# A change to a kernel

A Trainium2 kernel in Tile for eight cores. Each change is traced through the code before it is run; then its result is given, and at the end why.

## The inputs

From the reference program:

~~~python
D_MODEL = 1024
BATCH = 1
SEQ = 1024
DEPTH = 1
N_BRANCH = 4
MIX = D_MODEL // 4
ML_HEADS = 4
ML_DH = MIX // ML_HEADS
ML_CHUNK = 64
GLA_HEADS = 4
GLA_DH = MIX // GLA_HEADS
GLA_RANK = 16
GLA_TAU = 16.0
GLA_CHUNK = 16
CONF_WIDTH = 31
SC_WIDTH = 3
FFN_WIDTH = 3
FFN_HIDDEN = ((8 * D_MODEL // 3 + 255) // 256) * 256
EPS = 1e-6
IN_SPLITS = (
    ("ml_q", MIX), ("ml_k", MIX), ("ml_v", MIX), ("ml_o", MIX),
    ("ml_i", ML_HEADS), ("ml_f", ML_HEADS),
    ("gla_q", MIX), ("gla_k", MIX), ("gla_v", MIX), ("gla_r", MIX), ("gla_a", GLA_RANK),
    ("conf", 2 * MIX),
    ("sc", 3 * MIX),
    ("gate", N_BRANCH * D_MODEL),
)
IN_WIDTH = sum(w for _, w in IN_SPLITS)
kernel_name = "hybrid_gated_mlstm_gla_conformer_shortconv_block"
_drawn_inputs = setup_float32
def setup_float32(seed: int = 0) -> dict:
    key = jax.random.key(0)
    keys = list(jax.random.split(key, 40))
    def nrm(shape, scale):
        return jax.random.normal(keys.pop(), shape, jnp.float32) * scale
    L = DEPTH
    D = D_MODEL
    return {
        "x": nrm((BATCH, SEQ, D), 1.0),
        "c": nrm((BATCH, D), 1.0),
        "ada_w": nrm((L, D, 6 * D), 0.5 * D ** -0.5),
        "ada_b": nrm((L, 6 * D), 0.02),
        "tm_pre_g": 1.0 + nrm((L, D), 0.05),
        "tm_post_g": 1.0 + nrm((L, D), 0.05),
        "cm_pre_g": 1.0 + nrm((L, D), 0.05),
        "cm_post_g": 1.0 + nrm((L, D), 0.05),
        "w_in": nrm((L, D, IN_WIDTH), D ** -0.5),
        "ml_i_bias": nrm((L, ML_HEADS), 0.1),
        "ml_f_bias": 3.0 + nrm((L, ML_HEADS), 0.5),
        "ml_norm_g": 1.0 + nrm((L, MIX), 0.05),
        "w_ml_out": nrm((L, MIX, D), MIX ** -0.5),
        "gla_w_a2": nrm((L, GLA_RANK, MIX), GLA_RANK ** -0.5),
        "gla_a_bias": nrm((L, MIX), 0.1),
        "gla_norm_g": 1.0 + nrm((L, MIX), 0.05),
        "w_gla_out": nrm((L, MIX, D), MIX ** -0.5),
        "conf_dw_w": nrm((L, CONF_WIDTH, MIX), CONF_WIDTH ** -0.5),
        "conf_dw_b": nrm((L, MIX), 0.02),
        "conf_ln_g": 1.0 + nrm((L, MIX), 0.05),
        "conf_ln_b": nrm((L, MIX), 0.02),
        "w_conf_out": nrm((L, MIX, D), MIX ** -0.5),
        "conf_out_b": nrm((L, D), 0.02),
        "sc_dw_w": nrm((L, SC_WIDTH, MIX), SC_WIDTH ** -0.5),
        "w_sc_out": nrm((L, MIX, D), MIX ** -0.5),
        "merge_gate_b": nrm((L, N_BRANCH * D), 0.02),
        "w_o": nrm((L, D, D), D ** -0.5),
        "ffn_w_up": nrm((L, D, 2 * FFN_HIDDEN), D ** -0.5),
        "ffn_dw_w": nrm((L, FFN_WIDTH, 2 * FFN_HIDDEN), FFN_WIDTH ** -0.5),
        "ffn_w_down": nrm((L, FFN_HIDDEN, D), FFN_HIDDEN ** -0.5),
    }
def setup_float32(seed=0):
    import zlib
    import numpy as np
    out = dict(_drawn_inputs(seed))
    spreads = {}
    factors = {'tm_post_g': 3.828,
     'cm_pre_g': 2.903,
     'cm_post_g': 3.894,
     'ml_i_bias': 64.0,
     'ml_norm_g': 8.0,
     'gla_a_bias': 8.0,
     'gla_norm_g': 8.0,
     'conf_dw_b': 8.0,
     'conf_ln_g': 8.0,
     'conf_ln_b': 40.845,
     'conf_out_b': 29.215,
     'merge_gate_b': 8.0}
    for name, (base, spread) in spreads.items():
        noise = np.random.default_rng([zlib.crc32(name.encode()), seed]).standard_normal(out[name].shape)
        drawn = base * np.exp(spread * noise) if base else spread * noise
        out[name] = __import__('jax').numpy.asarray(drawn.astype(out[name].dtype))
    for name, factor in factors.items():
        out[name] = (out[name] * factor).astype(out[name].dtype)
    return out
def setup_inputs():
    return {k: jnp.asarray(v).astype(jnp.bfloat16) for k, v in setup_float32(0).items()}
~~~

## The kernel

This version passes the check below. Parts that the changes do not touch are left out, as marked.

~~~python
import numpy as np
import ml_dtypes
import concourse.bass as bass
import concourse.tile as tile
from concourse import mybir
from concourse import replica_groups as rgm
from concourse.libnrt import PhysicalAddress
BF = mybir.dt.bfloat16
F = mybir.dt.float32
I16 = mybir.dt.int16
A = mybir.ActivationFunctionType
O = mybir.AluOpType
X = mybir.AxisListType.X
ds = bass.ds
G8 = [list(range(8))]
EPS = 1e-6
NEG = -1e30
HW = 352
def input_shard_spec():
    return {
        "c": (None, ("core_a", "core_b", "hbm")),
        "ada_w": (None, ("core_a", "core_b", "hbm"), None),
    }
# ... lines 24 to 44 left out
def kernel(tc, ins, outs):
    nc = tc.nc
    V, S, P, T = nc.vector, nc.scalar, nc.gpsimd, nc.tensor
# ... lines 48 to 54 left out
    with tc.sbuf_pool(name="sb", bufs=1) as sb, tc.sbuf_pool(name="rot", bufs=2) as rot, \
            tc.psum_pool(name="ps", bufs=1) as ps:
        def psum(shape, dt, tag, bufs, name):
            return ps.tile(shape, dt, tag=tag, bufs=bufs, name=name)
        def mm(shape, name, dt=F):
            return psum(shape, dt, "mm", 4, name)
        def sm(shape, name, dt=F):
            return psum(shape, dt, "sm", 4, name)
        def t_(shape, dt, name, **k):
            return sb.tile(shape, dt, name=name, **k)
        live = []
        cap_now = [3.3]
        def ld(out, in_, cost=0.0, q=None, cap=None):
            cap = cap or cap_now[0]
            d = (q or nc.sync).dma_start(out=out, in_=in_)
            if cost:
                tot = 0.0
                for prev, c_ in reversed(live):
                    tot += c_
                    if tot >= cap:
                        tc.add_manual_dep(d.ins, prev.ins.name,
# ... lines 76 to 80 left out
        def v128(name):
            return ins[name][0, :].rearrange("(r c) -> r c", c=128)
# ... lines 83 to 88 left out
        xh = [t_([128, 4, 1024], BF, f"x_sb{h}", tag=f"bigA{h}") for h in range(2)]
# ... lines 90 to 106 left out
        cob = t_([128, 1024], BF, "cob")
        x_own = t_([128, 1024], BF, "x_own")
        ada_r = t_([128, 4096], BF, "ada_r", tag="w_up_s")
        ident, ones, negm = cb[:, 0, :], cb[:, 1, :], cb[:, 2, :]
        ndexp, ones4, d4 = cf[:, 0:512], cf[:, 512:640], cf[:, 640:644]
        oneh, ngm, nj0 = co[:, 0:8], co[:, 8:16], co[:, 16:24]
        def load_x(q):
            for tt in (2 * q, 2 * q + 1):
                ld(xh[tt // 4][:, tt % 4, :], x_d[:, tt, :], 0.8)
        def load_w1(j):
            ld(w1[j][:], w_in[:, :, ds(offs[j], 128)], 1.5)
        def load_wg(b):
            for k in (0, 4):
                ld(wg[b][:, k:k + 4], w_in[:, k:k + 4, ds(pid * 128 + 3352 + 1024 * b, 128)], 0.75)
# ... lines 121 to 126 left out
        def row(r0, n, src):
            ld(R3[r0:r0 + n, :], src)
# ... lines 129 to 159 left out
        epsh = t_([128, 8], F, "epsh")
        epsc = t_([128, 1], F, "epsc")
        cbias = t_([128, 2], F, "cbias")
        nz = t_([4, 128], F, "nz")
# ... lines 164 to 167 left out
        pay = t_([128, 140], F, "pay")
        sA = t_([128, 8, 128], BF, "sA")
        sB = t_([128, 8, 128], BF, "sB")
        sC = t_([128, 8, 160], BF, "sC")
        rA = t_([128, 8, 128], BF, "rA")
        rB = t_([128, 8, 128], BF, "rB")
        rC = t_([128, 8, 160], BF, "rC")
        V.memset(warm_in[:], 0.0)
        V.memset(R2[:], 0.0)
        V.memset(cob[:], 0.0)
        V.memset(on1[:], 1.0)
        V.memset(epsh[:], -0.5)
        V.memset(epsc[:], EPS)
        V.memset(cbias[:, 0:1], EPS)
        V.memset(cbias[:, 1:2], float(np.log(0.5)))
# ... lines 183 to 188 left out
        V.memset(pay[:, 139:140], 0.0)
        V.memset(sC[:, 0, 0:32], 0.0)
        keep = tc.keep_in_program_order
        keep(S.preload_act_table_set("natural_log_exp_and_others"))
        def a2a(dst, src, pat="R p S f -> S p R f"):
            with tc.collective(replica_groups=G8, shared_outs=[dst], sems=1) as cc:
                inc = cc.remote_dma_broadcast_einops(dst, src, remote_sem=cc.sems[0], rearrange=pat)
                cc.wait_inc(cc.sems[0], inc, acquire=[dst])
        def ag(dst, src):
            with tc.collective(replica_groups=G8, shared_outs=[dst], sems=1) as cc:
                inc = cc.remote_dma_broadcast_einops(dst, src, remote_sem=cc.sems[0], repeat="R p f -> S p R f")
                cc.wait_inc(cc.sems[0], inc, acquire=[dst])
        ET = mybir.EngineType
        with tc.manual_schedule(engines={ET.PE, ET.Activation, ET.DVE, ET.Pool}):
            ce = t_([128, 4], F, "ce")
            S.activation(ce[:, 0:1], c_sb[:], A.Exp, scale=-1.0)
            V.tensor_scalar(out=ce[:, 1:2], in0=ce[:, 0:1], scalar1=1.0, scalar2=None, op0=O.add)
            V.reciprocal(ce[:, 2:3], ce[:, 1:2])
            cs = t_([128, 1], BF, "cs")
            V.tensor_tensor(out=cs[:], in0=ce[:, 2:3], in1=c_sb[:], op=O.mult)
            def mod_mm(w, n, name):
                pm = sm([128, 32], "pm" + name)
                for i in range(n):
                    T.matmul(pm[:, i:i + 1], w[:, 128 * i:128 * i + 128], cs[:], start=True, stop=True)
                mine = t_([128, n], F, "mm" + name)
                V.tensor_copy(mine[:], pm[:, 0:n])
                ev = t_([128, 8, n], F, "me" + name)
                res = t_([128, n], F, "mr" + name)
                def fin(bias):
                    V.tensor_reduce(out=res[:], in_=ev[:].rearrange("p r i -> p i r"), axis=X, op=O.add)
                    V.tensor_tensor(out=res[:], in0=res[:], in1=bias, op=O.add)
                return res, ev, mine, fin
            mod_t, ev_t, mine_t, fin_t = mod_mm(ada_t, 16, "t")
            ag(ev_t[:], mine_t[:])
            wbg = t_([128, 8, 256], BF, "wbg", tag="ada_t")
            ld(wbg[:], w_in[:, :, 2584:2840], 1.6)
            def to_cols(R, n, name):
                v = t_([128, n], F, name)
                pv = sm([128, n], "pv", BF)
                T.transpose(pv[:], R[0:n, :], ident[0:n, 0:n])
                V.tensor_copy(v[:], pv[:])
                return v
            v0 = to_cols(R0, 56, "v0")
            G1 = t_([128, 8], F, "G1")
            SH1 = mod_t[:, 0:8]
            ssq = t_([128, 8], F, "ssq")
            lnx = t_([128, 8], F, "lnx")
            rs = t_([128, 8], F, "rs")
            hTf = t_([128, 8, 1024], BF, "hT", tag="bigB0")
            hTh = [hTf[:, 4 * i:4 * i + 4, :] for i in range(2)]
            def sq_a(tt):
                jk = rot.tile([128, 1024], BF, name="jk", tag="jk")
                S.activation(jk[:], xh[tt // 4][:, tt % 4, :], A.Square, accum_out=ssq[:, tt:tt + 1])
            def sq_v(tt):
                jv = rot.tile([128, 1024], BF, name="jv", tag="jk")
                V.scalar_tensor_tensor(out=jv[:], in0=xh[tt // 4][:, tt % 4, :], scalar=1.0, in1=xh[tt // 4][:, tt % 4, :],
                                       op0=O.mult, op1=O.mult, accum_out=ssq[:, tt:tt + 1])
            def rstd_x(q):
                sl = slice(2 * q, 2 * q + 2)
                S.activation(lnx[:, sl], ssq[:, sl], A.Ln, scale=1.0 / 1024, bias=epsc[:])
                S.activation(rs[:, sl], lnx[:, sl], A.Exp, scale=-0.5)
            def x_scale(q):
                h = q // 2
                for tt in (2 * q, 2 * q + 1):
                    V.tensor_scalar(out=xh[h][:, tt % 4, :], in0=xh[h][:, tt % 4, :], scalar1=rs[:, tt:tt + 1], scalar2=None, op0=O.mult)
            def x_tr(h):
                px = []
                for kp in range(4):
                    p_ = (mm if h == 0 else sm)([128, 2, 512], "px", BF)
                    if h == 1 and kp == 0:
                        for _ in range(44):
                            T.transpose(p_[:, 0, 0:128], warm_in[:, 0:128], ident)
                    for k2 in range(2):
                        kt = 2 * kp + k2
                        for tt in range(4):
                            T.transpose(p_[:, k2, 128 * tt:128 * tt + 128], xh[h][:, tt, 128 * kt:128 * kt + 128], ident)
                        px.append(p_[:, k2, :])
                return px
            def ev_x(h, px, kt, on_act=False):
                o = hTh[kt // 4][:, kt % 4, 512 * h:512 * h + 512]
                if on_act:
                    S.activation(o, px[kt], A.Identity, scale=G1[:, kt:kt + 1], bias=SH1[:, kt:kt + 1])
                else:
                    V.tensor_scalar(out=o, in0=px[kt], scalar1=G1[:, kt:kt + 1], scalar2=SH1[:, kt:kt + 1],
                                    op0=O.mult, op1=O.add)
            def warm(n):
                pw = mm([128, 512], "warm")
                for i in range(n):
                    T.matmul(pw[:], ident, warm_in[:], start=True, stop=True)
            warm(8)
            sq_a(0)
            sq_v(1)
            rstd_x(0)
            sq_a(2)
            sq_v(3)
            rstd_x(1)
            x_scale(0)
            x_scale(1)
            sq_v(5)
            pvw = sm([128, 68], "pvw", BF)
            T.transpose(pvw[:], R1[:], ident[0:68, 0:68])
            cw = t_([128, 68], BF, "cw")
            V.tensor_copy(cw[:, 0:6], pvw[:, 0:6])
            V.tensor_scalar(out=cw[:, 6:68], in0=pvw[:, 6:68], scalar1=0.5, scalar2=None, op0=O.mult)
            fin_t(v0[:, 8:24])
            V.scalar_tensor_tensor(out=G1[:], in0=mod_t[:, 8:16], scalar=1.0, in1=v0[:, 0:8], op0=O.add, op1=O.mult)
            px0 = x_tr(0)
            sq_a(4)
            sq_a(6)
            rstd_x(2)
            sq_a(7)
            rstd_x(3)
            x_scale(2)
            ev_x(0, px0, 0)
            x_scale(3)
            px1 = x_tr(1)
            for kt in range(1, 8):
                ev_x(0, px0, kt, kt in (2, 3, 6, 7))
            for kt in range(8):
                ev_x(1, px1, kt, kt in (2, 3, 6, 7))
            hTo = t_([128, 8, 128], BF, "hTo")
            V.tensor_copy(hTo[:, 0:4], hTh[0][:, :, ds(pid * 128, 128)])
            S.activation(hTo[:, 4:8], hTh[1][:, :, ds(pid * 128, 128)], A.Copy)
            hv = t_([128, 16], F, "hv")
            dg = t_([128, 68, 128], BF, "dg", tag="bigD")
            def diag(eng, i0):
                eng.tensor_tensor(out=dg[:, i0:i0 + 4, :], in0=ident.unsqueeze(1).to_broadcast([128, 4, 128]),
                                  in1=cw[:, i0:i0 + 4].unsqueeze(2).to_broadcast([128, 4, 128]), op=O.mult)
            for i0 in range(0, 32, 4):
                diag(P, i0)
            cap_now[0] = 1.5
            load_wg(1)
            load_wg(0)
            ld(cob[0:1, :], ins["conf_out_b"][:, :])
            for q in range(4):
                ld(ada_r[:, 1024 * q:1024 * q + 1024], ada_d[:, 2048 + 1024 * q:3072 + 1024 * q], 0.8)
            wouts = []
            xa = [t_([128, 4, 1024], BF, f"w_b{h}", tag=f"bigA{h}") for h in range(2)]
            for i, nm in enumerate(("w_sc_out", "w_conf_out", "w_gla_out", "w_ml_out")):
                w = xa[i // 2][:, 2 * (i % 2):2 * (i % 2) + 2, :]
                for k in range(2):
                    ld(w[:, k], ins[nm][0, 128 * k:128 * k + 128, :], 0.8)
                wouts.append(w)
            w_sc, w_conf, w_gla, w_ml = wouts
            w_o = t_([128, 8, 1024], BF, "w_o_s")
            for k in range(8):
                ld(w_o[:, k], ins["w_o"][0, 128 * k:128 * k + 128, :], 0.8)
# ... lines 336 to 340 left out
            w_dn = []
            def load_dn(j, tag):
                r0, r1 = ((0, 128), (128, 256), (256, 352))[j]
                w = t_([128, 8, 1024], BF, f"w_dn{j}", tag=tag)
                for s4 in range(8):
                    ld(w[0:r1 - r0, s4], dn_d[r0:r1, s4, :], 0.8)
                w_dn.append(w)
            def proj(w, h, name, k0=0, k1=8, p_=None):
                p_ = p_ or mm([128, 512], name)
                for kt in range(k0, k1):
                    T.matmul(p_[:], w[:, kt, :], hTh[kt // 4][:, kt % 4, 512 * h:512 * h + 512], start=kt == 0, stop=kt == 7)
                return p_
            def toks(p_):
                return p_[:].rearrange("p (s t) -> p s t", s=4)
            gs = [t_([128, 8, 128], BF, f"gs{i}") for i in range(4)]
            gr = [t_([128, 8, 128], BF, f"gr{i}") for i in range(4)]
            def gate(b, h):
                return proj(wg[b], h, "p2")
            def gate_fin(b, h, p2):
                S.activation(gs[b][:, 4 * h:4 * h + 4, :], toks(p2), A.Tanh, scale=0.5, bias=hv[:, b:b + 1])
            def a2a_many(pairs):
                with tc.collective(replica_groups=G8, shared_outs=[d[:] for d, _, _ in pairs], sems=len(pairs)) as cc:
                    incs = []
                    for i, (d, s_, kind) in enumerate(pairs):
                        kw = {"rearrange": "R p S f -> S p R f"} if kind else {"repeat": "R p f -> S p R f"}
                        incs.append(cc.remote_dma_broadcast_einops(d[:], s_[:], remote_sem=cc.sems[i], **kw))
                    for i, (d, _, _) in enumerate(pairs):
                        cc.wait_inc(cc.sems[i], incs[i], acquire=[d[:]])
# ... lines 369 to 440 left out
            def decay(i):
                n = 32 * (i + 1)
                V.tensor_tensor(out=D3[:, :, o3[i]:o3[i] + n], in0=bg[:, :, n - 1:n].to_broadcast([128, 2, n]), in1=bg[:, :, 0:n], op=O.subtract)
# ... lines 444 to 450 left out
            PW = t_([128, 4, 128], BF, "PW")
# ... lines 452 to 581 left out
            GM = t_([128, 10, 8], F, "GM")
# ... lines 583 to 591 left out
            L = t_([128, 6, 8], F, "Lw")
# ... lines 593 to 611 left out
            def prods(eng, c0, n, w_, j0, j1):
                nj = j1 - j0
                eng.tensor_tensor(out=prod[:, j0:j1, c0:c0 + 2 * n].rearrange("p j (a e) -> p j a e", a=2),
                                  in0=stb[:, j0:j1, c0:c0 + 2 * n].rearrange("p j (a e) -> p j a e", a=2),
                                  in1=w_[:, :, j0:j1].rearrange("p a j -> p j a").unsqueeze(3).to_broadcast([128, nj, 2, n]), op=O.mult)
# ... lines 617 to 629 left out
            def conv(i):
                for k in range(31):
                    T.matmul(pc[:, i, :], dg[:, 6 + 2 * k + i, :], cu[:, i, 2 + k:130 + k], start=k == 0, stop=k == 30)
# ... lines 633 to 652 left out
            tsl = [slice(0, 64), slice(64, 128)]
            def branch(b, w, u):
                pys = []
                for hh in range(2):
                    py = mm([128, 4, 128], "py")
                    for k4 in range(4):
                        kt = 4 * hh + k4
                        for i in range(2):
                            T.matmul(py[:, k4, :], w[:, i, 128 * kt:128 * kt + 128], u[:, i, :], start=i == 0,
                                     stop=(i == 1 and b != 2))
                        if b == 2:
                            T.matmul(py[:, k4, :], cob[:, 128 * kt:128 * kt + 128], ones, start=False, stop=True)
                    pys.append(py)
                return pys
            def gated(b, pys, hh, t=slice(0, 128)):
                hs = slice(4 * hh, 4 * hh + 4)
                V.scalar_tensor_tensor(out=mg[b][:, hs, t], in0=gr[b][:, hs, t], scalar=1.0, in1=pys[hh][:, :, t], op0=O.add, op1=O.mult)
            pX = sm([128, 4, 65], "pX")
            for h in range(4):
                a, b = h // 2, h % 2
                T.matmul(pX[:, h, :], qzm[:, a, b, :], Cst[:, 65 * a:65 * a + 65], start=True, stop=True)
            pO = sm([128, 4, 64], "pO")
            for h in range(4):
                a, b = h // 2, h % 2
                T.matmul(pO[:, h, :], ATg[:, h, :], vtg[:, 64 * h:64 * h + 64], start=True, stop=False)
                T.matmul(pO[:, h, :], qI[:, a, b, :], Cst[:, 130 + 64 * a:194 + 64 * a], start=False, stop=True)
            pct = sm([128, 2, 128], "pct", BF)
            for i in range(2):
                T.transpose(pct[:, i, :], cd[:, i, :], ident)
            gate_fin(2, 1, p21)
            H = t_([128, 8, 64], F, "H")
            hq = t_([128, 8, 64], F, "hq")
            den = t_([128, 2, 4], F, "den")
            hss = t_([128, 2, 8], F, "hss")
            hs2 = t_([128, 8], F, "hs2")
            Hn = t_([128, 8, 64], BF, "Hn")
            uT = t_([128, 4, 128], BF, "uT")
            S.activation(H[:, 4:8], pO[:], A.Copy)
            S.activation(hq[:, 4:8], pO[:], A.Square)
            bst = t_([128, 6], F, "bst")
            bag = t_([128, 4], F, "bag")
            V.tensor_tensor(out=hx[:, 1], in0=pX[:], in1=ex3[:, 1].unsqueeze(2).to_broadcast([128, 4, 65]), op=O.mult)
            V.bn_stats(bst[:], pct[:].rearrange("p a c -> p (a c)"))
            V.bn_aggr(bag[:, 0:2], bst[:])
# ... lines 697 to 702 left out
            V.reciprocal(den[:, 1], den[:, 0])
            V.tensor_tensor(out=H[:, 0:4], in0=hx[:, 0, :, 0:64], in1=den[:, 1].unsqueeze(2).to_broadcast([128, 4, 64]), op=O.mult)
            S.activation(hq[:, 0:4], H[:, 0:4], A.Square)
            V.tensor_reduce(out=hss[:, 0, 4:8], in_=hq[:, 4:8], axis=X, op=O.add)
            V.tensor_scalar(out=hs2[:, 4:8], in0=hss[:, 0, 4:8], scalar1=1.0 / 64, scalar2=EPS, op0=O.mult, op1=O.add)
            V.tensor_reduce(out=hss[:, 0, 0:4], in_=hq[:, 0:4], axis=X, op=O.add)
            V.tensor_scalar(out=hs2[:, 0:4], in0=hss[:, 0, 0:4], scalar1=1.0 / 64, scalar2=EPS, op0=O.mult, op1=O.add)
            P.tensor_tensor(out=hss[:, 1], in0=hs2[:], in1=epsh[:], op=O.pow)
            cn = t_([128, 256], BF, "cn")
            V.tensor_scalar(out=cn[:], in0=pct[:].rearrange("p a c -> p (a c)"), scalar1=bag[:, 0:1], scalar2=bag[:, 3:4],
                            op0=O.subtract, op1=O.mult)
            xTo = t_([128, 8, 128], BF, "xTo")
            pxo = sm([128, 8, 128], "pxo", BF)
            for k in range(8):
                T.transpose(pxo[:, k, :], x_own[:, 128 * k:128 * k + 128], ident)
            S.activation(xTo[:], pxo[:], A.Copy)
            y3 = branch(3, w_sc, us)
            for hh in range(2):
                gated(3, y3, hh)
            p10 = gate(1, 0)
            gate_fin(1, 0, p10)
            for i in range(4):
                S.activation(og[:, i, :], og[:, i, :], A.Identity, scale=hv[:, 4 + i:5 + i], bias=hv[:, 4 + i:5 + i])
            V.tensor_tensor(out=og[:, 2:4], in0=og[:, 2:4], in1=rB[:, 6:8, :], op=O.mult)
            fin_r(v0[:, 24:56])
            Gp = t_([128, 8], F, "Gp")
            V.tensor_tensor(out=Gp[:], in0=mod_r[:, 0:8], in1=v1[:, 8:16], op=O.mult)
            G2 = t_([128, 8], F, "G2")
            V.scalar_tensor_tensor(out=G2[:], in0=mod_r[:, 16:24], scalar=1.0, in1=v1[:, 16:24], op0=O.add, op1=O.mult)
            SH2 = mod_r[:, 8:16]
            Gc = t_([128, 8], F, "Gc")
            V.tensor_tensor(out=Gc[:], in0=mod_r[:, 24:32], in1=v1[:, 24:32], op=O.mult)
            V.tensor_tensor(out=Hn[:], in0=H[:], in1=hss[:, 1].unsqueeze(2).to_broadcast([128, 8, 64]), op=O.mult)
            p11 = gate(1, 1)
            gate_fin(1, 1, p11)
            a2a_many([(gr[2], gs[2], 1), (gr[1], gs[1], 1)])
            pcn = sm([128, 2, 128], "pcn", BF)
            for i in range(2):
                T.transpose(pcn[:, i, :], cn[:, 128 * i:128 * i + 128], ident)
            cv = t_([128, 2, 128], F, "cv")
            for i in range(2):
                S.activation(cv[:, i, :], pcn[:, i, :], A.Identity, scale=hv[:, 8 + i:9 + i], bias=hv[:, 10 + i:11 + i])
            ct2 = t_([128, 2, 128], F, "ct2")
            S.activation(ct2[:], cv[:], A.Tanh)
            pu = sm([128, 4, 128], "pu", BF)
            for i in range(4):
                T.transpose(pu[:, i, :], Hn[:, 2 * i:2 * i + 2, :].rearrange("p a b -> p (a b)"), ident)
            V.tensor_tensor(out=uT[:], in0=pu[:], in1=og[:], op=O.mult)
            p00 = gate(0, 0)
            gate_fin(0, 0, p00)
            uc = t_([128, 2, 128], BF, "uc")
            V.scalar_tensor_tensor(out=uc[:], in0=ct2[:], scalar=1.0, in1=cv[:], op0=O.add, op1=O.mult)
            p01 = gate(0, 1)
            gate_fin(0, 1, p01)
            a2a_many([(gr[0], gs[0], 1)])
            keep(S.preload_act_table_set("natural_log_exp_and_others"))
            bc = [128, 8, 64]
            GB = [t_([128, 8, 64], BF, f"GB{i}", tag=("D1", "PW", "ATm")[i]) for i in range(3)]
            for i, g_ in enumerate((Gp[:], G2[:], SH2)):
                S.activation(GB[i][:], g_.unsqueeze(2).to_broadcast(bc), A.Copy)
            y1 = branch(1, w_gla, uT[:, 2:4])
            load_dn(1, "bigB0")
            for hh in range(2):
                gated(1, y1, hh)
            V.tensor_tensor(out=mg[3][:], in0=mg[3][:], in1=mg[1][:], op=O.add)
            y2 = branch(2, w_conf, uc)
            for hh in range(2):
                gated(2, y2, hh)
            y0 = branch(0, w_ml, uT[:, 0:2])
            V.tensor_tensor(out=mg[1][:], in0=mg[3][:], in1=mg[2][:], op=O.add)
            for t in tsl:
                for hh in range(2):
                    gated(0, y0, hh, t)
                V.tensor_tensor(out=mg[0][:, :, t], in0=mg[0][:, :, t], in1=mg[1][:, :, t], op=O.add)
            xsq = t_([128, 8, 128], BF, "xsq", tag="H")
            S.activation(xsq[:], xTo[:], A.Square)
            pxx = sm([128, 128], "pxx")
            for k in range(8):
                T.matmul(pxx[:], ones, xsq[:, k, :], start=k == 0, stop=k == 7)
            sxx = t_([128, 128], F, "sxx")
            S.activation(sxx[:], pxx[:], A.Copy)
            def warm_on(rhs, n):
                pw = sm([128, 512], "warm")
                for i in range(n):
                    T.matmul(pw[:], ident, rhs, start=True, stop=True)
            warm_on(mg[1][:, 0:4, :], 3)
            mgd = mg[0]
            x1h = t_([128, 8, 128], BF, "x1h", tag="prod")
            h2a = [t_([128, 2, 8, 4, 64], BF, f"h2a{i}", tag=f"bigA{i}") for i in range(2)]
            h2 = t_([128, 2, 8, 64], BF, "h2", tag="mg1")
            ysq = t_([128, 2, 8, 64], BF, "ysq", tag="hq")
            wsq = t_([128, 2, 8, 64], BF, "wsq", tag="H")
            wx = t_([128, 2, 8, 64], BF, "wx", tag="gs2")
            wy = t_([128, 2, 8, 64], BF, "wy", tag="gs3")
            x1g = t_([128, 2, 8, 64], BF, "x1g", tag="gs1")
            rst = t_([128, 4, 2, 64], F, "rst")
            qd = t_([128, 2, 64], F, "qd")
            def w_o_part(h, hh):
                p3 = mm([128, 4, 64], "p3")
                for d4_ in range(4):
                    d = 4 * hh + d4_
                    for kt in range(8):
                        T.matmul(p3[:, d4_, :], w_o[:, kt, 128 * d:128 * d + 128], mgd[:, kt, tsl[h]], start=kt == 0, stop=kt == 7)
                return p3
            def colsum(sq):
                pq = sm([128, 64], "pq")
                for k in range(8):
                    T.matmul(pq[:], ones, sq[:, k, :], start=k == 0, stop=k == 7)
                return pq
            def rstd(src, i, scale, bias):
                S.activation(rst[:, i, 0, :], src, A.Ln, scale=scale, bias=cbias[:, 0:1])
                if bias is None:
                    S.activation(rst[:, i, 1, :], rst[:, i, 0, :], A.Exp, scale=-0.5)
                else:
                    S.activation(rst[:, i, 1, :], rst[:, i, 0, :], A.Exp, scale=-0.5, bias=bias)
                return rst[:, i, 1, :]
            def rows_(r_, n=8):
                return r_.unsqueeze(1).to_broadcast([128, n, 64])
            def post_sq(h, p3):
                a, b = slice(0, 4), slice(4, 8)
                S.activation(ysq[:, h, a], p3[0][:], A.Square)
                V.tensor_tensor(out=wy[:, h, b], in0=p3[1][:], in1=GB[0][:, b], op=O.mult)
                S.activation(ysq[:, h, b], p3[1][:], A.Square)
                V.tensor_tensor(out=wy[:, h, a], in0=p3[0][:], in1=GB[0][:, a], op=O.mult)
                S.activation(wsq[:, h], wy[:, h], A.Square)
                V.tensor_tensor(out=wx[:, h], in0=wy[:, h], in1=xTo[:, :, tsl[h]], op=O.mult)
            def post(h):
                py_ = colsum(ysq[:, h])
                r1 = rstd(py_[:], h, 0.25 / 1024, cbias[:, 1:2])
                yield
                pc_ = colsum(wx[:, h])
                pw_ = colsum(wsq[:, h])
                q = qd[:, h]
                V.tensor_tensor(out=q, in0=pw_[:], in1=r1, op=O.mult)
                V.scalar_tensor_tensor(out=q, in0=pc_[:], scalar=2.0, in1=q, op0=O.mult, op1=O.add)
                V.tensor_tensor(out=q, in0=q, in1=r1, op=O.mult)
                V.tensor_tensor(out=q, in0=q, in1=sxx[:, tsl[h]], op=O.add)
                V.tensor_scalar(out=q, in0=q, scalar1=0.0, scalar2=None, op0=O.max)
                r2 = rstd(q, 2 + h, 1.0 / 1024, None)
                V.tensor_tensor(out=wy[:, h], in0=wy[:, h], in1=rows_(r1), op=O.mult)
                V.tensor_tensor(out=x1h[:, :, tsl[h]], in0=wy[:, h], in1=xTo[:, :, tsl[h]], op=O.add)
                V.tensor_tensor(out=x1g[:, h], in0=x1h[:, :, tsl[h]], in1=GB[1][:], op=O.mult)
                for c in range(2):
                    ks = slice(4 * c, 4 * c + 4)
                    V.tensor_tensor(out=h2[:, h, ks], in0=x1g[:, h, ks], in1=rows_(r2, 4), op=O.mult)
                    V.tensor_tensor(out=h2[:, h, ks], in0=h2[:, h, ks], in1=GB[2][:, ks], op=O.add)
                dst = [h2a[h][:, c].rearrange("p s k t -> p s (k t)") for c in range(2)]
                src = [h2[:, h, 4 * c:4 * c + 4].rearrange("p k t -> p (k t)") for c in range(2)]
                with tc.collective(replica_groups=G8, shared_outs=dst, sems=2) as cc:
                    incs = [cc.remote_dma_broadcast_einops(dst[c], src[c], remote_sem=cc.sems[c], repeat="R p f -> S p R f") for c in range(2)]
                    for c in range(2):
                        cc.wait_inc(cc.sems[c], incs[c], acquire=[dst[c]])
            x1t = [t_([66, 1024], BF, f"x1t{h}", tag=("hx", "x1t1")[h]) for h in range(2)]
            def x1_tr(h):
                n = 62 if h == 0 else 66
                px1_ = sm([128, 8, 128], "px1", BF)
                for o_, t in ((0, slice(2, 64)),) if h == 0 else ((0, slice(64, 128)), (64, slice(0, 2))):
                    for d in range(8):
                        T.transpose(px1_[o_:o_ + t.stop - t.start, d, :], x1h[:, d, t], ident)
                S.activation(x1t[h][0:n, :], px1_[0:n].rearrange("p a b -> p (a b)"), A.Copy)
            p3a = [w_o_part(0, 0), w_o_part(0, 1)]
            p3b = [w_o_part(1, 0)]
            post_sq(0, p3a)
            post0 = post(0)
            next(post0)
            p3b.append(w_o_part(1, 1))
            load_dn(2, "w_o_s")
            for _ in post0:
                pass
            post_sq(1, p3b)
            x1_tr(0)
            warm_on(h2[:, 0].rearrange("p k t -> p (k t)"), 4)
            def rest():
                for _ in post(1):
                    pass
            v2 = to_cols(R2, 18, "v2")
            U = [[t_([128, 1160], BF, f"U{j}{g}", tag=(f"w1_{j}", f"wg{j}")[g]) for g in range(2)] for j in range(3)]
            for j in range(3):
                for g in range(2):
                    V.memset(U[j][g][:, 0:66], 0.0)
                    V.memset(U[j][g][:, 1090:1092], 0.0)
            sa_tags = (("sA", "sB", "sC"), ("gr2", "gr3", "wg3"))
            ra_tags = (("rA", "rB", "rC"), ("x_own", "hTo", "mg0"))
            NT = (62, 66)
            def up(h, j, between=None):
                M = 128 if j < 2 else 96
                accs = []
                pus = [mm([128, 8, 64], "pup") for g in range(2)]
                for c, g in ((0, 0), (0, 1), (1, 0), (1, 1)) if between else ((0, 0), (1, 0), (0, 1), (1, 1)):
                        if between and (c, g) == (1, 0):
                            between()
                        for kt in range(4 * c, 4 * c + 4):
                            T.matmul(pus[g][0:M], w_up[:, kt, g, 128 * j:128 * j + M], h2a[h][:, c, :, kt % 4, :], start=kt == 0, stop=kt == 7)
                for g in range(2):
                    pu_ = pus[g]
                    u = U[j][g]
                    S.activation(u[0:M, 66:1090].rearrange("p (s t) -> p s t", s=8)[:, :, tsl[h]], pu_[0:M], A.Copy)
                    if h == 0:
                        base = u[0:M, 66:1090].rearrange("p (s t) -> p s t", s=8)
                        w_ = [base[:, :, 2 - k:64 - k] for k in range(3)]
                        nw, n = 8, 62
                    else:
                        w_ = [u[0:M, 2 - k:1154 - k].rearrange("p (w i) -> p w i", w=9)[:, :, 0:66] for k in range(3)]
                        nw, n = 9, 66
                    acc = t_([128, nw, n], BF, f"acc{h}{j}{g}", tag=f"gs{2 * (j % 2) + g}")
                    wv = v2[0:M, 9 * g + 3 * j:9 * g + 3 * j + 3]
                    a_ = acc[0:M]
                    S.activation(a_, w_[0], A.Copy, scale=wv[:, 2:3])
                    V.scalar_tensor_tensor(out=a_, in0=w_[1], scalar=wv[:, 1:2], in1=a_, op0=O.mult, op1=O.add)
                    V.scalar_tensor_tensor(out=a_, in0=w_[2], scalar=wv[:, 0:1], in1=a_, op0=O.mult, op1=O.add)
                    accs.append(acc)
                sl_ = t_(accs[0].shape, BF, f"sl{h}{j}", tag=f"gr{j % 2}")
                sa = t_([128, 8, NT[h]], BF, f"sa{h}{j}", tag=sa_tags[h][j])
                ra = t_([128, 8, NT[h]], BF, f"ra{h}{j}", tag=ra_tags[h][j])
                if M < 128:
                    V.memset(sa[96:128], 0.0)
                S.activation(sl_[0:M], accs[0][0:M], A.Silu)
                if h == 0:
                    V.tensor_tensor(out=sa[0:M], in0=sl_[0:M], in1=accs[1][0:M], op=O.mult)
                else:
                    V.tensor_tensor(out=sa[0:M, :, 0:64], in0=sl_[0:M, 1:9, 0:64], in1=accs[1][0:M, 1:9, 0:64], op=O.mult)
                    V.tensor_tensor(out=sa[0:M, :, 64:66], in0=sl_[0:M, 0:8, 64:66], in1=accs[1][0:M, 0:8, 64:66], op=O.mult)
                a2a(ra[:], sa[:])
                return ra
# ... lines 927 to 949 left out
            def down_mm(h, acts, p_, d0, n_d):
                for d in range(d0, d0 + n_d):
                    for j in range(3):
                        M = 128 if j < 2 else 96
                        for s in range(8):
                            T.matmul(p_[:, d - d0, 0:NT[h]], w_dn[j][0:M, s, 128 * d:128 * d + 128], acts[j][0:M, s, :],
                                     start=(j == 0 and s == 0), stop=(j == 2 and s == 7))
            rcol = t_([128, 2, 2], F, "rcol")
            def down_sq(h, p_, d0, n_d):
                n, sl = NT[h], slice(d0, d0 + n_d)
                S.activation(fsq[:, sl, 0:n], p_[:, :, 0:n], A.Square)
                V.tensor_tensor(out=ob[h][:, sl], in0=p_[:, :, 0:n], in1=Gc[:, sl].unsqueeze(2).to_broadcast([128, n_d, n]), op=O.mult)
            dps = {}
            def down_tr(h, d0, n_d):
                n = NT[h]
                if h not in dps:
                    dps[h] = (sm([128, 8, 128], "po", BF), sm([128, 8], "pqf"))
                po, pq = dps[h]
                for k in range(d0, d0 + n_d):
                    T.matmul(pq[0:n, 0:1], fsq[:, k, 0:n], ones[:, 0:1], start=k == 0, stop=k == 7)
                for d in range(d0, d0 + n_d):
                    T.transpose(po[0:n, d, :], ob[h][:, d, :], ident)
            def down_fin(h):
                n = NT[h]
                po, pq = dps[h]
                S.activation(rcol[0:n, h, 0:1], pq[0:n, 0:1], A.Ln, scale=1.0 / 1024, bias=cbias[0:n, 0:1])
                S.activation(rcol[0:n, h, 1:2], rcol[0:n, h, 0:1], A.Exp, scale=-0.5)
                for c in range(2):
                    cs_ = slice(512 * c, 512 * c + 512)
                    V.scalar_tensor_tensor(out=ot[h][0:n, cs_], in0=po[0:n, 4 * c:4 * c + 4, :].rearrange("p a b -> p (a b)"),
                                           scalar=rcol[0:n, h, 1:2], in1=x1t[h][0:n, cs_], op0=O.mult, op1=O.add)
                gather0(list(land[h]), [ot[h][0:n, 512 * c:512 * c + 512] for c in range(2)])
                for c in range(2):
                    cs_ = slice(512 * c, 512 * c + 512)
                    fo = land[h][c]
                    if h == 0:
                        nc.sync.dma_start(out=out_r[2:64, :, cs_], in_=fo[0:62])
                    else:
                        nc.sync.dma_start(out=out_r[64:128, :, cs_], in_=fo[0:64])
                        nc.sync.dma_start(out=out_r[0:2, :, cs_], in_=fo[64:66])
            actA = [up(0, 0, rest), up(0, 1), up(0, 2)]
            x1_tr(1)
            actB = [up(1, j) for j in range(3)]
            keep(S.preload_act_table_set("natural_log_exp_and_others"))
            pda = mm([128, 8, 64], "pda")
            down_mm(0, actA, pda, 0, 8)
            down_sq(0, pda, 0, 8)
            pdb = [mm([128, 6, 66], "pdb0"), mm([128, 2, 66], "pdb1")]
            down_mm(1, actB, pdb[0], 0, 3)
            down_tr(0, 0, 8)
# ... lines 1000 to 1008 left out
~~~

## The check

Each version is built for the chip and then run in the instruction-level simulator with its race detector on. The run must end, and the outputs must be finite and agree with the reference within bounds. A version can fail by a data race, a semaphore race, a deadlock, NaN or inf, wrong values, a read of memory that it has not written, or a refusal by the build. The simulator fills memory that was never written with NaN and refuses most reads of bytes that still belong to an earlier tile. Tile gives a tile its slot at its first write; tiles of one tag take their slots in the order in which the code first writes them, while other ready work may be reordered; a deadlock over slots is found when the kernel is built.

## Change 1, to the kernel above

~~~diff
--- before.py
+++ after.py
@@ -206,6 +206,26 @@
             V.reciprocal(ce[:, 2:3], ce[:, 1:2])
             cs = t_([128, 1], BF, "cs")
             V.tensor_tensor(out=cs[:], in0=ce[:, 2:3], in1=c_sb[:], op=O.mult)
+            G1 = t_([128, 8], F, "G1")
+            ssq = t_([128, 8], F, "ssq")
+            lnx = t_([128, 8], F, "lnx")
+            rs = t_([128, 8], F, "rs")
+            hTf = t_([128, 8, 1024], BF, "hT", tag="bigB0")
+            hTh = [hTf[:, 4 * i:4 * i + 4, :] for i in range(2)]
+            def sq_a(tt):
+                jk = rot.tile([128, 1024], BF, name="jk", tag="jk")
+                S.activation(jk[:], xh[tt // 4][:, tt % 4, :], A.Square, accum_out=ssq[:, tt:tt + 1])
+            def sq_v(tt):
+                jv = rot.tile([128, 1024], BF, name="jv", tag="jk")
+                V.scalar_tensor_tensor(out=jv[:], in0=xh[tt // 4][:, tt % 4, :], scalar=1.0, in1=xh[tt // 4][:, tt % 4, :],
+                                       op0=O.mult, op1=O.mult, accum_out=ssq[:, tt:tt + 1])
+            def rstd_x(q):
+                sl = slice(2 * q, 2 * q + 2)
+                S.activation(lnx[:, sl], ssq[:, sl], A.Ln, scale=1.0 / 1024, bias=epsc[:])
+                S.activation(rs[:, sl], lnx[:, sl], A.Exp, scale=-0.5)
+            sq_a(0)
+            sq_v(1)
+            rstd_x(0)
             def mod_mm(w, n, name):
                 pm = sm([128, 32], "pm" + name)
                 for i in range(n):
@@ -229,24 +249,7 @@
                 V.tensor_copy(v[:], pv[:])
                 return v
             v0 = to_cols(R0, 56, "v0")
-            G1 = t_([128, 8], F, "G1")
             SH1 = mod_t[:, 0:8]
-            ssq = t_([128, 8], F, "ssq")
-            lnx = t_([128, 8], F, "lnx")
-            rs = t_([128, 8], F, "rs")
-            hTf = t_([128, 8, 1024], BF, "hT", tag="bigB0")
-            hTh = [hTf[:, 4 * i:4 * i + 4, :] for i in range(2)]
-            def sq_a(tt):
-                jk = rot.tile([128, 1024], BF, name="jk", tag="jk")
-                S.activation(jk[:], xh[tt // 4][:, tt % 4, :], A.Square, accum_out=ssq[:, tt:tt + 1])
-            def sq_v(tt):
-                jv = rot.tile([128, 1024], BF, name="jv", tag="jk")
-                V.scalar_tensor_tensor(out=jv[:], in0=xh[tt // 4][:, tt % 4, :], scalar=1.0, in1=xh[tt // 4][:, tt % 4, :],
-                                       op0=O.mult, op1=O.mult, accum_out=ssq[:, tt:tt + 1])
-            def rstd_x(q):
-                sl = slice(2 * q, 2 * q + 2)
-                S.activation(lnx[:, sl], ssq[:, sl], A.Ln, scale=1.0 / 1024, bias=epsc[:])
-                S.activation(rs[:, sl], lnx[:, sl], A.Exp, scale=-0.5)
             def x_scale(q):
                 h = q // 2
                 for tt in (2 * q, 2 * q + 1):
@@ -276,15 +279,12 @@
                 for i in range(n):
                     T.matmul(pw[:], ident, warm_in[:], start=True, stop=True)
             warm(8)
-            sq_a(0)
-            sq_v(1)
-            rstd_x(0)
+            x_scale(0)
             sq_a(2)
             sq_v(3)
             rstd_x(1)
-            x_scale(0)
+            sq_v(5)
             x_scale(1)
-            sq_v(5)
             pvw = sm([128, 68], "pvw", BF)
             T.transpose(pvw[:], R1[:], ident[0:68, 0:68])
             cw = t_([128, 68], BF, "cw")
@@ -711,16 +711,9 @@
             cn = t_([128, 256], BF, "cn")
             V.tensor_scalar(out=cn[:], in0=pct[:].rearrange("p a c -> p (a c)"), scalar1=bag[:, 0:1], scalar2=bag[:, 3:4],
                             op0=O.subtract, op1=O.mult)
-            xTo = t_([128, 8, 128], BF, "xTo")
-            pxo = sm([128, 8, 128], "pxo", BF)
-            for k in range(8):
-                T.transpose(pxo[:, k, :], x_own[:, 128 * k:128 * k + 128], ident)
-            S.activation(xTo[:], pxo[:], A.Copy)
-            y3 = branch(3, w_sc, us)
-            for hh in range(2):
-                gated(3, y3, hh)
             p10 = gate(1, 0)
             gate_fin(1, 0, p10)
+            V.tensor_tensor(out=Hn[:], in0=H[:], in1=hss[:, 1].unsqueeze(2).to_broadcast([128, 8, 64]), op=O.mult)
             for i in range(4):
                 S.activation(og[:, i, :], og[:, i, :], A.Identity, scale=hv[:, 4 + i:5 + i], bias=hv[:, 4 + i:5 + i])
             V.tensor_tensor(out=og[:, 2:4], in0=og[:, 2:4], in1=rB[:, 6:8, :], op=O.mult)
@@ -732,7 +725,6 @@
             SH2 = mod_r[:, 8:16]
             Gc = t_([128, 8], F, "Gc")
             V.tensor_tensor(out=Gc[:], in0=mod_r[:, 24:32], in1=v1[:, 24:32], op=O.mult)
-            V.tensor_tensor(out=Hn[:], in0=H[:], in1=hss[:, 1].unsqueeze(2).to_broadcast([128, 8, 64]), op=O.mult)
             p11 = gate(1, 1)
             gate_fin(1, 1, p11)
             a2a_many([(gr[2], gs[2], 1), (gr[1], gs[1], 1)])
@@ -744,14 +736,14 @@
                 S.activation(cv[:, i, :], pcn[:, i, :], A.Identity, scale=hv[:, 8 + i:9 + i], bias=hv[:, 10 + i:11 + i])
             ct2 = t_([128, 2, 128], F, "ct2")
             S.activation(ct2[:], cv[:], A.Tanh)
+            p00 = gate(0, 0)
+            gate_fin(0, 0, p00)
+            uc = t_([128, 2, 128], BF, "uc")
+            V.scalar_tensor_tensor(out=uc[:], in0=ct2[:], scalar=1.0, in1=cv[:], op0=O.add, op1=O.mult)
             pu = sm([128, 4, 128], "pu", BF)
             for i in range(4):
                 T.transpose(pu[:, i, :], Hn[:, 2 * i:2 * i + 2, :].rearrange("p a b -> p (a b)"), ident)
             V.tensor_tensor(out=uT[:], in0=pu[:], in1=og[:], op=O.mult)
-            p00 = gate(0, 0)
-            gate_fin(0, 0, p00)
-            uc = t_([128, 2, 128], BF, "uc")
-            V.scalar_tensor_tensor(out=uc[:], in0=ct2[:], scalar=1.0, in1=cv[:], op0=O.add, op1=O.mult)
             p01 = gate(0, 1)
             gate_fin(0, 1, p01)
             a2a_many([(gr[0], gs[0], 1)])
@@ -760,20 +752,14 @@
             GB = [t_([128, 8, 64], BF, f"GB{i}", tag=("D1", "PW", "ATm")[i]) for i in range(3)]
             for i, g_ in enumerate((Gp[:], G2[:], SH2)):
                 S.activation(GB[i][:], g_.unsqueeze(2).to_broadcast(bc), A.Copy)
-            y1 = branch(1, w_gla, uT[:, 2:4])
-            load_dn(1, "bigB0")
+            y3 = branch(3, w_sc, us)
             for hh in range(2):
-                gated(1, y1, hh)
-            V.tensor_tensor(out=mg[3][:], in0=mg[3][:], in1=mg[1][:], op=O.add)
-            y2 = branch(2, w_conf, uc)
-            for hh in range(2):
-                gated(2, y2, hh)
-            y0 = branch(0, w_ml, uT[:, 0:2])
-            V.tensor_tensor(out=mg[1][:], in0=mg[3][:], in1=mg[2][:], op=O.add)
-            for t in tsl:
-                for hh in range(2):
-                    gated(0, y0, hh, t)
-                V.tensor_tensor(out=mg[0][:, :, t], in0=mg[0][:, :, t], in1=mg[1][:, :, t], op=O.add)
+                gated(3, y3, hh)
+            xTo = t_([128, 8, 128], BF, "xTo")
+            pxo = sm([128, 8, 128], "pxo", BF)
+            for k in range(8):
+                T.transpose(pxo[:, k, :], x_own[:, 128 * k:128 * k + 128], ident)
+            S.activation(xTo[:], pxo[:], A.Copy)
             xsq = t_([128, 8, 128], BF, "xsq", tag="H")
             S.activation(xsq[:], xTo[:], A.Square)
             pxx = sm([128, 128], "pxx")
@@ -781,20 +767,44 @@
                 T.matmul(pxx[:], ones, xsq[:, k, :], start=k == 0, stop=k == 7)
             sxx = t_([128, 128], F, "sxx")
             S.activation(sxx[:], pxx[:], A.Copy)
+            def branch_t(b, w, u, t):
+                py = mm([128, 8, 64], "py")
+                for kt in range(8):
+                    for i in range(2):
+                        T.matmul(py[:, kt, :], w[:, i, 128 * kt:128 * kt + 128], u[:, i, t], start=i == 0, stop=(i == 1 and b != 2))
+                    if b == 2:
+                        T.matmul(py[:, kt, :], cob[:, 128 * kt:128 * kt + 128], ones[:, 0:64], start=False, stop=True)
+                return py
+            def gated_t(b, py, t):
+                V.scalar_tensor_tensor(out=mg[b][:, :, t], in0=gr[b][:, :, t], scalar=1.0, in1=py[:], op0=O.add, op1=O.mult)
+            def add_t(a, b, t):
+                V.tensor_tensor(out=mg[a][:, :, t], in0=mg[a][:, :, t], in1=mg[b][:, :, t], op=O.add)
+            def branches(t):
+                return [branch_t(1, w_gla, uT[:, 2:4], t), branch_t(2, w_conf, uc, t), branch_t(0, w_ml, uT[:, 0:2], t)]
+            def merge(ys, t):
+                gated_t(1, ys[0], t)
+                add_t(1, 3, t)
+                gated_t(2, ys[1], t)
+                add_t(1, 2, t)
+                gated_t(0, ys[2], t)
+                add_t(0, 1, t)
+            yA = branches(tsl[0])
+            merge(yA, tsl[0])
+            load_dn(1, "bigB0")
             def warm_on(rhs, n):
                 pw = sm([128, 512], "warm")
                 for i in range(n):
                     T.matmul(pw[:], ident, rhs, start=True, stop=True)
-            warm_on(mg[1][:, 0:4, :], 3)
+            warm_on(mg[1][:, :, 0:64], 3)
             mgd = mg[0]
             x1h = t_([128, 8, 128], BF, "x1h", tag="prod")
             h2a = [t_([128, 2, 8, 4, 64], BF, f"h2a{i}", tag=f"bigA{i}") for i in range(2)]
             h2 = t_([128, 2, 8, 64], BF, "h2", tag="mg1")
             ysq = t_([128, 2, 8, 64], BF, "ysq", tag="hq")
             wsq = t_([128, 2, 8, 64], BF, "wsq", tag="H")
-            wx = t_([128, 2, 8, 64], BF, "wx", tag="gs2")
-            wy = t_([128, 2, 8, 64], BF, "wy", tag="gs3")
-            x1g = t_([128, 2, 8, 64], BF, "x1g", tag="gs1")
+            wx = t_([128, 2, 8, 64], BF, "wx", tag="sA")
+            wy = t_([128, 2, 8, 64], BF, "wy", tag="sB")
+            x1g = t_([128, 2, 8, 64], BF, "x1g", tag="sC")
             rst = t_([128, 4, 2, 64], F, "rst")
             qd = t_([128, 2, 64], F, "qd")
             def w_o_part(h, hh):
@@ -832,6 +842,7 @@
                 yield
                 pc_ = colsum(wx[:, h])
                 pw_ = colsum(wsq[:, h])
+                yield
                 q = qd[:, h]
                 V.tensor_tensor(out=q, in0=pw_[:], in1=r1, op=O.mult)
                 V.scalar_tensor_tensor(out=q, in0=pc_[:], scalar=2.0, in1=q, op0=O.mult, op1=O.add)
@@ -861,20 +872,27 @@
                         T.transpose(px1_[o_:o_ + t.stop - t.start, d, :], x1h[:, d, t], ident)
                 S.activation(x1t[h][0:n, :], px1_[0:n].rearrange("p a b -> p (a b)"), A.Copy)
             p3a = [w_o_part(0, 0), w_o_part(0, 1)]
-            p3b = [w_o_part(1, 0)]
             post_sq(0, p3a)
             post0 = post(0)
             next(post0)
-            p3b.append(w_o_part(1, 1))
-            load_dn(2, "w_o_s")
+            next(post0)
+            yB = branches(tsl[1])
             for _ in post0:
                 pass
-            post_sq(1, p3b)
             x1_tr(0)
+            merge(yB, tsl[1])
             warm_on(h2[:, 0].rearrange("p k t -> p (k t)"), 4)
-            def rest():
+            def mid_b():
+                p3b = sm([128, 8, 64], "p3b")
+                for d in range(8):
+                    for kt in range(8):
+                        T.matmul(p3b[:, d, :], w_o[:, kt, 128 * d:128 * d + 128], mgd[:, kt, tsl[1]], start=kt == 0, stop=kt == 7)
+                load_dn(2, "w_o_s")
+                post_sq(1, [p3b[:, 0:4], p3b[:, 4:8]])
+            def end_b():
                 for _ in post(1):
                     pass
+                keep(S.preload_act_table_set("silu_and_others"))
             v2 = to_cols(R2, 18, "v2")
             U = [[t_([128, 1160], BF, f"U{j}{g}", tag=(f"w1_{j}", f"wg{j}")[g]) for g in range(2)] for j in range(3)]
             for j in range(3):
@@ -987,7 +1005,7 @@
                     else:
                         nc.sync.dma_start(out=out_r[64:128, :, cs_], in_=fo[0:64])
                         nc.sync.dma_start(out=out_r[0:2, :, cs_], in_=fo[64:66])
-            actA = [up(0, 0, rest), up(0, 1), up(0, 2)]
+            actA = [up(0, 0, mid_b), up(0, 1, end_b), up(0, 2)]
             x1_tr(1)
             actB = [up(1, j) for j in range(3)]
             keep(S.preload_act_table_set("natural_log_exp_and_others"))
~~~

### Trace

1. The hunks, in order.
 - (a) `G1`, `ssq`, `lnx`, `rs`, `hTf` and the square helpers move above `mod_mm`. `sq_a(0)`, `sq_v(1)`, `rstd_x(0)` now run before the modulation matmuls (tag `jk`, pool `rot`, 2 bufs).
 - (b) `x_scale(0)` goes before `sq_a(2)`, and `sq_v(5)` before `x_scale(1)` (`xh`).
 - (c) `xTo`, `pxo`, `y3` and `gated(3)` move down; `Hn` moves up.
 - (d) `p00` and `uc` move ahead of `pu`.
 - (e) Branches 1, 2, 0 become token halves: `branch_t` with PSUM tag `mm`, `[128,8,64]` fp32, plus `merge` on `mg`, `gr`.
 - (f) `wx`, `wy`, `x1g` change tags from `gs2`, `gs3`, `gs1` to `sA`, `sB`, `sC`.
 - (g) `post` gains a second yield. `yB` and `merge(yB, tsl[1])` are placed around the end of `post0`.
 - (h) `p3b` becomes one `sm` tile inside `mid_b`; `post(1)` runs in `end_b`, inside `up(0, 1)`.

2. Hunks a and b: is any statistic read before it is written? `rstd_x(0)` reads `ssq[:, 0:2]`, written by `sq_a(0)` and `sq_v(1)` just above. `epsc` is set by `V.memset(epsc[:], EPS)` earlier. `x_scale(0)` overwrites token tiles 0 and 1 after their squares, while `sq_v(5)` reads `xh[1]`, index 1, which `x_scale(1)` (tiles 2 and 3, in `xh[0]`) does not touch. `jk` tiles have one writer each and no reader. Closed.

3. Hunks c and d: `Hn` reads `hss[:, 1]`, written by the `P.tensor_tensor(... op=O.pow)` above its new place, and `H`, also complete. `xTo` is first read by `S.activation(xsq[:], xTo[:], A.Square)`, after its copy. `xsq` has tag `H`, and the last reader of `H` is the `Hn` multiply, earlier. `uc` reads `ct2` and `cv`, both above it. Closed.

4. Hunk e: the PSUM shape. `[128,8,64]` fp32 is 512 × 4 = 2048 bytes, one bank. In `branch_t` each `kt` opens with `start=i == 0` on its own 64 columns. The Trainium skill's PSUM page says that the first matmul of a group clears written-bits over the whole bank and leaves data, so a finished group keeps its sums. For `kt` 0, 1, ..., 7 each group ends before the next begins; for `b == 2` the `cob` matmul with `ones[:, 0:64]` closes it. The same holds for `p3b`, with eight `kt` per `d`. Closed.

5. Can the four `mm` slots lock? `yA` takes three after `y3`'s two, which `gated(3, ...)` frees. `p3a` takes two and `yB` three: the third waits for `post_sq(0, p3a)`, already issued on ACT and DVE. `yB` is held until `merge(yB, tsl[1])`. Between, PE needs only `sm` tiles, in `x1_tr(0)`, and later `warm_on`. The two `pup` tiles come after the merge. No cycle arises from PSUM alone.

6. Hunk f: `sA` now holds `wx`, but `sa_tags[0][0]` is `sA`, so `sa00` is written at the end of `up(0, 0)` while `colsum(wx[:, 1])` runs in `end_b`, inside `up(0, 1)`. Is that a cycle? `sa00`, on DVE, waits for that PE matmul. Before it, PE runs `up(0, 0)`, four `c == 0` matmuls into each `up(0, 1)` tile, and `colsum(ysq[:, 1])`. `ysq` and `wx` half 1 are written in `mid_b`, earlier on ACT and DVE. In `sm`, `p3b`, `py_`, `pc_`, `pw_` come to four, with `p3b` freed by `post_sq(1, ...)`, also earlier. PE can reach the read without `sa00`, so this is a stall, not a lock. `wy` and `x1g` end inside `post(1)`, ahead of `sa01` and `sa02` on DVE. Closed.

7. Hunk g: the other tags first written in `post(0)`. `h2a0` takes `bigA0`, where `w_sc` and `w_conf` lie. The last `w_conf` read is in `yB = branches(tsl[1])`, on PE before the rest of `post0`. That PE work needs nothing from the rest of `post0`. Closed.

8. `h2` is declared with `tag="mg1"`. Its first write is `V.tensor_tensor(out=h2[:, h, ks], in0=x1g[:, h, ks], ...)` with `h = 0`, `c = 0`, after the second yield, so in the loop `for _ in post0`. Who holds `mg1` then? The `mg` list's definition is left out. The `mg0` in `ra_tags` stands beside `x_own` and `hTo`, which are tile names used as default tags, and `mg[1]` at 8 × 128 × 2 = 2048 bytes equals `h2` at 2 × 8 × 64 × 2. So `mg1` reads as the tag of `mg[1]`, in pool `sb` with `bufs=1`: a single slot.

9. Before the change, the last use of `mg[1]` was `warm_on(mg[1][:, 0:4, :], 3)`, ahead of any `h2` write. After it, `merge(yB, tsl[1])` follows the end of `post0`: `gated_t(1, ys[0], t)` writes `mg[1][:, :, 64:128]`, `add_t(1, 3, t)` and `add_t(1, 2, t)` update it, and `add_t(0, 1, t)` reads it. The release of `mg[1]` depends on all its accessors, so it comes after these four.

10. Could those accesses run before the `h2` write? Both sides are DVE instructions inside `tc.manual_schedule(engines={ET.PE, ET.Activation, ET.DVE, ET.Pool})`, which keeps the written order on that engine. The `h2` write stands first and waits for the slot; the accesses that free it stand behind it in the same stream. No other engine can free the slot, and `bufs=1` offers no second one. The cycle is closed: `h2` waits for `mg[1]`'s release, which waits for `gated_t(1, yB[0], ...)`, which waits behind `h2`.

11. Remaining places. `gr[b]` half 1 is read by `merge(yB, ...)` before `sl_` takes `gr0` and `gr1` in `up`. `load_dn(2, "w_o_s")` follows the last `w_o` read in `mid_b`. `p3b[:, 0:4]` indexed with `[:]` stays an access pattern. `gather0` is left out and not judged.

12. Weighing: step 6 is only a stall. Step 10 is independent of timing and sits in a tag that the diff left unchanged while moving its last user later. The one reservation is the unseen `mg` definition. The forecast is a deadlock over the `mg1` slot, found when the kernel is built.

Verdict before the run: it deadlocks (chance of passing: 6 in 100).

### Result

The version deadlocked.

~~~text
concourse.bass_interp.DeadlockException: Deadlock detected!
Tile w_dn2_1575 (needed by I-1576, InstDMACopy from kernel.py::69) is waiting for a slot of tag 'w_o_s' of pool 'sb' (bufs=1); all of that tag's slots are held by w_o_s_473.
Tile h2_1261 (needed by I-1441, InstTensorTensor from kernel.py::858) is waiting for a slot of tag 'mg1' of pool 'sb' (bufs=1); all of that tag's slots are held by mg1_999.
If the tiles on a line above must be live at the same time, raise bufs= for their tag or give some of them another tag.
Core 0, ins I-1442, InstTensorTensor from kernel.py::859 deadlocked waiting for instruction I-1441, InstTensorTensor from kernel.py::858 to complete in instruction I-1442
Core 0, ins I-1443, InstTensorTensor from kernel.py::858 deadlocked waiting for instruction I-1442, InstTensorTensor from kernel.py::859 to start in instruction I-1443
Core 0, ins I-1444, InstTensorTensor from kernel.py::859 deadlocked waiting for instruction I-1443, InstTensorTensor from kernel.py::858 to complete in instruction I-1444
Core 0, ins I-1447, InstRemoteDMABroadcastHostgenTriggerAnt from kernel.py::863 deadlocked waiting for instruction I-1442, InstTensorTensor from kernel.py::859 to complete in instruction I-1447
Core 0, ins I-1448, InstRemoteDMABroadcastHostgenTriggerAnt from kernel.py::863 deadlocked waiting for instruction I-1444, InstTensorTensor from kernel.py::859 to complete in instruction I-1448
Core 0, ins I-1448, InstRemoteDMABroadcastHostgenTriggerAnt from kernel.py::863 deadlocked waiting for instruction I-1447, InstRemoteDMABroadcastHostgenTriggerAnt from kernel.py::863 to start in instruction I-1448
Core 0, ins I-1449, InstRemoteWaitInc from kernel.py::865 deadlocked waiting for instruction I-1447, InstRemoteDMABroadcastHostgenTriggerAnt from kernel.py::863 to complete in instruction I-1449
[cut]
~~~

## Trying a fix

Steps 9 and 10 found this: h2_1261, needed by I-1441, waits for mg1_999 in tag mg1, bufs=1. The w_dn2_1575 line, waiting on w_o_s_473, follows from it. The message is cut. A repair needs a 2048-byte slot free before post0 ends; gs2, vacated by wx, supplies it.

~~~diff
--- before.py
+++ after.py
@@ -800,5 +800,5 @@
             x1h = t_([128, 8, 128], BF, "x1h", tag="prod")
             h2a = [t_([128, 2, 8, 4, 64], BF, f"h2a{i}", tag=f"bigA{i}") for i in range(2)]
-            h2 = t_([128, 2, 8, 64], BF, "h2", tag="mg1")
+            h2 = t_([128, 2, 8, 64], BF, "h2", tag="gs2")
             ysq = t_([128, 2, 8, 64], BF, "ysq", tag="hq")
             wsq = t_([128, 2, 8, 64], BF, "wsq", tag="H")
~~~

The tile gs[2] is last read by its exchange, before post(0), so h2 no longer waits behind the second merge. The next gs2 tile is the acc of up(0, 1), written after end_b has issued the last sends from h2. Both tiles fit in 2048 bytes, so no space is added. That acc may stall on the sends, which do not need it. Hidden faults in left-out lines remain the main risk. Chance of passing: 87 in 100.

The patched version deadlocked.

~~~text
concourse.bass_interp.DeadlockException: Deadlock detected!
Tile w_dn2_1575 (needed by I-1576, InstDMACopy from kernel.py::69) is waiting for a slot of tag 'w_o_s' of pool 'sb' (bufs=1); all of that tag's slots are held by w_o_s_473.
Tile h2_1261 (needed by I-1441, InstTensorTensor from kernel.py::858) is waiting for a slot of tag 'gs2' of pool 'sb' (bufs=1); all of that tag's slots are held by mg2_1000.
If the tiles on a line above must be live at the same time, raise bufs= for their tag or give some of them another tag.
Core 0, ins I-1442, InstTensorTensor from kernel.py::859 deadlocked waiting for instruction I-1441, InstTensorTensor from kernel.py::858 to complete in instruction I-1442
Core 0, ins I-1443, InstTensorTensor from kernel.py::858 deadlocked waiting for instruction I-1442, InstTensorTensor from kernel.py::859 to start in instruction I-1443
[cut]
~~~

### A second try, on top of the first

The first try named the fault rightly, but its patch fell short: it moved the wait for h2_1261 to another branch tile. The message now says that I-1441 waits for gs2, held by mg2_1000, so the left-out mg list places mg[2] under gs2, and likely mg[3] under gs3. `merge(yB, tsl[1])` still writes mg[2] through `gated_t(2, ys[1], t)` behind the h2 write on DVE. The w_dn2_1575 line is again downstream, and the message is cut. A repair that gives `h2` another existing tag needs one outside mg, free before post0 resumes and not wanted until `end_b` ends. Tags gs0 and gs1 fail: `up(0, 0)` writes accs there before `post(1)`. x_own holds 1024 × 2 = 2048 bytes, is last read by the pxo transposes, and next serves ra10 in `up(1, 0)`.

~~~diff
--- before.py
+++ after.py
@@ -800,5 +800,5 @@
             x1h = t_([128, 8, 128], BF, "x1h", tag="prod")
             h2a = [t_([128, 2, 8, 4, 64], BF, f"h2a{i}", tag=f"bigA{i}") for i in range(2)]
-            h2 = t_([128, 2, 8, 64], BF, "h2", tag="gs2")
+            h2 = t_([128, 2, 8, 64], BF, "h2", tag="x_own")
             ysq = t_([128, 2, 8, 64], BF, "ysq", tag="hq")
             wsq = t_([128, 2, 8, 64], BF, "wsq", tag="H")
~~~

The pxo transposes precede both branch halves and need nothing from post0, so x_own is free when h2 is first written, and the second merge can follow. The next tile of that tag, ra10, belongs to up(1, 0), which already needs the gather of post(1), so its wait for the sends from h2 closes no cycle. No space is added. The risk is a left-out late reader of x_own, or a later fault that this one hid. Chance of passing: 86 in 100.

The patched version passed the check.

The run confirms that `h2` under `x_own` removes the deadlock for the check; the patched version was not run on a chip. It cures the fault and gives up no part of the change: `ra10` must now follow the sends from `h2`, but `up(1, 0)` already needs their gather. The first try's "gs2, vacated by wx, supplies it" guessed at the left-out `mg` list and is false: `mg2_1000` held it, so "h2 no longer waits behind the second merge" is false too. "last read by the pxo transposes" holds for the printed lines.

## Why change 1 failed

Deciding rule, from the stated check and the messages: a tile takes its slot at its first write, and the previous holder must be released first. With one slot, no access that must end before the old tile is released may itself wait for that write. On an engine kept in written order by `tc.manual_schedule`, such an access must therefore not stand behind the write.

In the earlier passing kernel, the merge and `warm_on(mg[1][:, 0:4, :], 3)` stood ahead of any `h2` write, which protected the tag.

On a chip. The build stops while the instructions are being ordered, so no program exists and nothing reaches a chip.

The trace in hindsight. The forecast was right, and steps 8 to 10 decided it. Recounted: `h2` is 2 × 8 × 64 × 2 = 2048 bytes, a `branch_t` tile is 512 × 4 = 2048 bytes, and the late `mg[1]` accesses are four.

Step 8 inferred the `mg1` tag from a left-out definition, and the first message settles it. Step 10 assumed that `manual_schedule` keeps written order, and the blocked chain agrees.

Hunk f gave no reason for moving `wx` off `gs2`. The first try's run shows one: under this change `mg[2]` holds that tag until the second merge.

The patched version keeps the `sA` reuse of step 6 and the PSUM order of steps 4 and 5, so those closings hold in the simulator. The `w_o_s` line is absent once `h2` has its new tag, so it was a consequence, and step 11 closed that place correctly.

To carry over. When a change moves a tile's last accesses later, find every tile that shares the slots of its tag. Then check that no access of the old tile that must end before the slot is free waits for the new tile's first write, either by standing behind it on the same manually ordered engine or through work on other engines. An access on another engine that can run without that write, as in step 6, costs only a stall. Before moving a tile to another tag, find that tag's holders too, those in left-out lines included.
